# Transformer block with dilated attention, convolution branch and routed mixture of experts

A Trainium2 kernel in raw Bass, and a series of changes to it. Each change is traced through the code, then its result is given.

The kernel mixes dilated attention with a convolution branch, applies a layer norm, routes each token to two of 16 experts and normalises again. The expert part runs in blocks of up to 128 token rows: Pool gathers rows into `xe` and scatters `ye`, the tensor engine runs `gate_up` and `down`, and the scalar and vector engines split weights and rows into a high and a low part. Block `i` runs its gate and up products beside the down products of block `i - 1`. The first blocks have fixed experts, while `block_table` on the vector engine writes `eti`, which holds the expert of each extra block and the extra block count, and raises `tables`. All order between engines comes from semaphores with counted thresholds, among them `sel_blk`, `idx_ready`, `xe_T`, `chunk_used`, `lo_ready` and `ye_ready`.

## The inputs

The reference program's inputs, by name, type and shape:

~~~text
x: float32 [1, 512, 1024]
w_in: float32 [1, 1024, 5376]
w_attn_out: float32 [1, 256, 1024]
w_conv_out: float32 [1, 512, 1024]
w_o: float32 [1, 1024, 1024]
conv_w: float32 [1, 31, 512]
conv_b: float32 [1, 512]
conv_ln_g: float32 [1, 512]
conv_ln_b: float32 [1, 512]
ln_mix_g: float32 [1, 1024]
ln_mix_b: float32 [1, 1024]
expert_w_gate_up: float32 [1, 16, 1024, 2048]
expert_w_down: float32 [1, 16, 1024, 1024]
ln_ffn_g: float32 [1, 1024]
ln_ffn_b: float32 [1, 1024]
router_w: float32 [1024, 16]
rel_bias: float32 [32, 12]
~~~

## The kernel

This version passes the check below. Parts that the changes do not touch are left out, as marked.

~~~python
from contextlib import ExitStack
import math
import numpy as np
import concourse.bass as bass
from concourse import mybir
F32 = mybir.dt.float32
F32R = mybir.dt.float32r
I32 = mybir.dt.int32
ALU = mybir.AluOpType
ACT = mybir.ActivationFunctionType
AX = mybir.AxisListType
P = 128
D = 1024
S = 512
NT = S // P
KT = D // P
HD = 64
NG = 3
DIL = (1, 4, 16)
HPG = 4
GW = HPG * HD
AW = NG * GW
CW = D // 2
CT = CW // P
TAPS = 31
NBUCKET = 32
MAXDIST = 2048
NE = 16
EG = 4
FF = D
IN_COLS = 3 * AW + 2 * CW + 2 * D
ALPHA = 2.0 ** 0.25
EPS = 1e-5
NEG = -1.0e30
GTW = 384
CH = 2048
CC = CH // KT
RM, HM = 3, 2
RE, HE = 12, 3
GU, DN = 8, 4
MAXBLK = 24
TAB = 32
def mixer_chunks():
    q0, k0, v0, u0, g0 = 0, AW, 2 * AW, 3 * AW, 3 * AW + 2 * CW
    out = []
    for half in range(2):
        out += [("in", u0 + half * CC), ("in", u0 + CW + half * CC)]
    for g in range(NG):
        out += [("in", q0 + g * GW), ("in", k0 + g * GW), ("in", v0 + g * GW)]
    out += [("in", g0 + D + c * CC) for c in range(4)]
    out += [("in", g0 + c * CC) for c in range(4)]
    out += [("conv", 0), ("conv", 1), ("attn", 0)]
    out += [("o", c) for c in range(4)]
    return out
CHUNKS = mixer_chunks()
NM = len(CHUNKS)
U_STEPS = range(0, 8)
QKV_STEPS = range(8, 26)
G1_STEPS = range(26, 34)
G0_STEPS = range(34, 42)
CONV_STEPS = range(42, 50)
ATTN_STEPS = range(50, 58)
UNITS = NG * NT
UNIT_STEP = [14 + u if u < 4 else 20 + u - 4 if u < 8 else 26 + u - 8 for u in range(UNITS)]
STEP_UNIT = {s: u for u, s in enumerate(UNIT_STEP)}
def chunk_of_step(s):
    if s < 42:
        return s // 2, s % 2 == 0, s % 2 == 1
    if s < 50:
        return 21 + (s - 42) // 4, (s - 42) % 4 == 0, (s - 42) % 4 == 3
    return 23, s == 50, s == 57
# ... lines 72 to 86 left out
CONV_PLAN = conv_plan()
STEP_END = [s for s in range(58) if chunk_of_step(s)[2]]
def tokens(row, g, i):
    return row[..., i * P:(i + 1) * P] if g == 0 else row[..., i::4]
def build(nc, x, w_in, w_attn_out, w_conv_out, w_o, conv_w, conv_b, conv_ln_g, conv_ln_b,
# ... lines 92 to 94 left out
    with ctx:
        base = (nc.sbuf_base + 63) // 64 * 64
        KB = 1024
        def at(name, shape, dt, kb):
            return nc.alloc_sbuf_tensor_at(name, shape, dt, offset=base + int(kb * KB)).ap()
        def sem(name):
            return ctx.enter_context(nc.semaphore(name))
# ... lines 102 to 130 left out
        RAW_KB = (32, 40, 48, 160, 176.5, 144, 152, 0, 8, 16, 24, 184.5)
# ... lines 132 to 147 left out
        def tiny(name, shape, dt=F32):
            n = int(np.prod(shape[1:])) * 4
            t = at(name, shape, dt, small[0])
            small[0] += (n + 31) // 32 * 32 / KB
            return t
# ... lines 153 to 201 left out
        ps = ctx.enter_context(nc.psum_tensor("ps", [P, 8, S], F32)).ap()
        gtab = nc.dram_tensor("gtab", [NG * HPG, P, GTW], F32).ap()
        x1d = nc.dram_tensor("x1d", [S, D], F32).ap()
        yd = nc.dram_tensor("yd", [2 * S, D], F32).ap()
# ... lines 206 to 237 left out
        bv, idv, sel_blk, idx_mm, idx_ready, xe_in, xe_T, xeh_ready, xel_ready = (
            sem(n) for n in ("bv", "idv", "sel_blk", "idx_mm", "idx_ready", "xe_in", "xe_T", "xeh_ready", "xel_ready"))
        silu_done, he_ready, he_T, heh_ready, hel_ready, ye_ready, y_out = (
            sem(n) for n in ("silu_done", "he_ready", "he_T", "heh_ready", "hel_ready",
# ... lines 242 to 257 left out
        def mixer_source(n):
            kind, c = CHUNKS[n]
            if kind == "in":
                return win_v[:, :, c:c + CC]
            if kind == "conv":
                return wco_v[:, :, c * 512:(c + 1) * 512]
            if kind == "attn":
                return wao_v
            return wo_v[:, 2 * c:2 * c + 2, :]
        def mixer_shape(tile, n):
            kind, _ = CHUNKS[n]
            k = {"in": KT, "conv": CT, "attn": 2, "o": 2}[kind]
            return tile.rearrange("p (k c) -> p k c", k=k)
        M_USES = [len(range(s, NM, RM)) for s in range(RM)] + [0] * (RE - RM)
        def landed(b, q):
            return b * 16 + 16 * (M_USES[q % RE] + q // RE + 1)
        block = ctx.enter_context(nc.Block())
        @block.sync
        def _(sp):
            def fetch(q, src):
                dst = raw_e[q % RE]
                if len(src.shape) == 3:
                    dst = dst.rearrange("p (k c) -> p k c", k=2)
                sp.dma_start(dst, src).then_inc(raw_in[q % RE], 16)
            def load(b, q, src):
                sp.wait_ge(lo_ready, b * 12 + (NM + q - RE + 1))
                fetch(q, src)
            def block_chunks(b, cur, prev):
                for c in range(GU):
                    load(b, GU + c, expert(wgu_v, cur)[c])
                for c in range(DN):
                    load(b, 2 * GU + c, expert(wdn_v, prev)[c])
            def expert(v, e):
                return v[e] if isinstance(e, int) else v[bass.ds(e, 1)].rearrange(
                    "a c p n -> (a c) p n" if len(v.shape) == 4 else "a c p k n -> (a c) p k n")
# ... lines 293 to 313 left out
            for c in range(GU):
# ... lines 315 to 319 left out
                else:
                    load(0, GU + c, wgu_v[1, c])
            for c in range(DN):
                load(0, 2 * GU + c, wdn_v[0, c])
            with sp.Fori(2, NE) as i:
                block_chunks(i - 1, i, i - 1)
            sp.wait_ge(tables, 1)
            nblk = sp.value_load(eti[0:1, TAB - 1:TAB], min_val=0, max_val=MAXBLK - 1 - NE) + NE
            with sp.If(nblk > NE):
                with sp.Fori(NE, nblk) as i:
                    cur = sp.value_load(eti[0:1, bass.ds(i, 1)], min_val=0, max_val=NE - 1)
                    prev = sp.value_load(eti[0:1, bass.ds(i - 1, 1)], min_val=0, max_val=NE - 1)
                    block_chunks(i - 1, cur, prev)
            final = sp.value_load(eti[0:1, bass.ds(nblk - 1, 1)], min_val=0, max_val=NE - 1)
            for c in range(DN):
                load(nblk - 1, GU + c, expert(wdn_v, final)[c])
            sp.wait_ge(lo_ready, nblk * 12 + (NM - RE + 6 + 1))
            for j, v in enumerate((ln_ffn_g, ln_ffn_b)):
                sp.dma_start(lnf[:, j], bass.AP(v.tensor, 0, [[0, P], [1, D]])).then_inc(lnf_in, 16)
            sp.wait_ge(y_out, nblk * 16)
            for t in range(NT):
                sp.dma_start(yt[t], yd_v[t]).then_inc(yt_in[t], 16)
# ... lines 342 to 349 left out
        def _(pool):
# ... lines 351 to 385 left out
                else:
                    pool.wait_ge(x1_last, 1)
                pool.dma_start(x1d_v[t], x1[:, t]).then_inc(x1_out, 16)
            pool.wait_ge(x1_out, 16 * NT)
            pool.memset(xe, 0.0).then_inc(xe_zero, 1)
            def gather(i):
                pool.wait_ge(idx_ready, i + 1)
                pool.sem_inc(gathers_begun, 1)
                pool.indirect_dma_start(xe, None, x1d, bass.IndirectOffsetOnAxis(gidx[:, 0:1], 0),
                                        bounds_check=S - 1, oob_is_err=False).then_inc(xe_in, 16)
            def scatter(i):
                pool.wait_ge(sidx_ready, i + 1)
                pool.wait_ge(ye_ready, i + 1)
                pool.sem_inc(scatters_begun, 1)
                pool.indirect_dma_start(yd, bass.IndirectOffsetOnAxis(sidx[:, 0:1], 0), ye, None,
                                        bounds_check=2 * S - 1, oob_is_err=False).then_inc(y_out, 16)
            pool.wait_ge(xe_zero, 1)
            gather(0)
            for i in range(2):
                pool.wait_ge(xe_T, i + 1)
                gather(i + 1)
            pool.wait_ge(tables, 1)
            nblk = pool.value_load(eti[0:1, TAB - 1:TAB], min_val=0, max_val=MAXBLK - 1 - NE) + NE
            with pool.Fori(2, nblk) as i:
                scatter(i - 2)
                pool.wait_ge(xe_T, i + 1)
                gather(i + 1)
            for k in (2, 1):
                scatter(nblk - k)
            pool.wait_ge(residual, 1)
            pool.wait_ge(lnf_in, 32)
            for t in range(1, NT + 1):
                if t < NT:
                    pool.wait_ge(fin_w, t)
                    pool.tensor_tensor(ot[t], yt[t][:, 0], x1[:, t], ALU.add).then_inc(fin_a, 1)
                if t >= 2:
                    pool.wait_ge(fin_s, t - 1)
                    pool.tensor_tensor(ot[t - 2], ot[t - 2], lnf[:, 1], ALU.add).then_inc(fin_ready, 1)
        @block.tensor
        def _(pe):
            def three(dst, a, b, c, d, first, last):
                pe.matmul(dst, a, c, start=first, stop=False)
                pe.matmul(dst, a, d, start=False, stop=False)
                return pe.matmul(dst, b, c, start=False, stop=last)
            pe.wait_ge(sq_in, 16)
# ... lines 431 to 436 left out
            def scores(u):
# ... lines 438 to 444 left out
                for a in range(2):
                    for m in range(2):
                        q = qk[a * HD:(a + 1) * HD, g % 2, 0, m]
                        k = qk[a * HD:(a + 1) * HD, g % 2, 1, m]
                        keys = k[:, (i - 1) * P:(i + 1) * P] if w > P else tokens(k, g, i)
                        mm = pe.matmul(ps[:, 2 + a, m * w:(m + 1) * w], tokens(q, g, i), keys, start=True, stop=True)
                mm.then_inc(att_s, 1)
            def transpose_probs(u):
# ... lines 453 to 479 left out
            for s in range(58):
                if s == 2:
# ... lines 482 to 489 left out
                    for g in range(NG):
                        pe.wait_ge(xl_ready, 6 + g)
                        pe.matmul(ps[0:HPG, 5 + g, 0:GTW],
                                  relb[:, HPG * g:HPG * (g + 1)],
                                  btab[:, g], start=True, stop=True).then_inc(gt_mm, 1)
                if s in STEP_UNIT:
                    scores(STEP_UNIT[s])
# ... lines 497 to 521 left out
                if s == 41:
                    pe.wait_ge(mixv, 10)
                    pe.wait_ge(c_silu, CT)
                    for m in range(2):
                        for g in range(NG):
                            pe.matmul(ps[:, 2 + NG * m + g], spair[:, m], lsT[:, g], start=True, stop=True
                                      ).then_inc(mix_F, 1)
                n, first, last = chunk_of_step(s)
# ... lines 530 to 581 left out
            def transpose_x1(t):
                if t < NT - 1:
                    pe.wait_ge(x1_ready, t + 1)
                else:
                    pe.wait_ge(x1_last, 1)
                for k in range(KT):
                    mm = pe.transpose(ps[:, 2 * t + k // 4, k % 4 * P:(k % 4 + 1) * P],
                                      x1[:, t, k * P:(k + 1) * P], ident)
                mm.then_inc(x1_T, 1)
# ... lines 591 to 614 left out
            def router_logits(t):
                pe.wait_ge(x1T_sb, t + 1)
                for k in range(KT):
                    mm = pe.matmul(ps[:, 2 * t, 0:NE], x1T[t % 2][:, k * P:(k + 1) * P], rw[:, k],
                                   start=(k == 0), stop=(k == KT - 1))
                mm.then_inc(logits, 1)
# ... lines 621 to 629 left out
            selv = sel.rearrange("p t e -> p (t e)")
            pe.matmul(ps[:, 1, 0:NT * NE], upper, selv, start=True, stop=True)
            pe.matmul(ps[:, 3, 0:NT * NE], ones, selv, start=True, stop=True).then_inc(rank_mm, 1)
            def lookup(i):
                pe.wait_ge(sel_blk, i + 1)
                for t in range(NT):
                    mm = pe.matmul(ps[:, 7, 0:2], pe_sel[:, t], blk[:, t, 0:2], start=(t == 0), stop=(t == NT - 1))
                mm.then_inc(idx_mm, 1)
            def transpose_rows(i):
                pe.wait_ge(xe_in, 16 * i + 16)
                for k in range(KT):
                    mm = pe.transpose(ps[:, 6 + k // 4, k % 4 * P:(k % 4 + 1) * P], xe[:, k * P:(k + 1) * P], ident)
                mm.then_inc(xe_T, 1)
            def gate_up(i, b, q0):
                pe.wait_ge(xel_ready, i + 1)
                pe.wait_ge(xeh_ready, i + 1)
                if q0:
                    pe.wait_ge(he_ready, i)
                for c in range(GU):
                    q = q0 + c
                    h_, l_ = hi_e[q % HE], lo_e[q % HE]
                    pe.wait_ge(lo_ready, b * 12 + (NM + q + 1))
                    for n, (rows, cols) in enumerate(((xeh, h_), (xeh, l_), (xel, h_))):
                        for k in range(4):
                            mm = pe.matmul(ps[:, k], rows[:, c], cols[:, k * 512:(k + 1) * 512],
                                           start=(c == 0 and n == 0), stop=(c == GU - 1 and n == 2))
                    mm.then_inc(chunk_used, 1)
                    if c == 1:
                        if q0:
                            pe.wait_ge(hel_ready, i)
                            pe.wait_ge(heh_ready, i)
                        lookup(i + 1)
                transpose_rows(i + 1)
            def down(i, b, q0, prev):
                pe.wait_ge(heh_ready, i + 1)
                pe.wait_ge(hel_ready, i + 1)
                if prev:
                    pe.wait_ge(ye_ready, i)
                for c in range(DN):
                    q = q0 + c
                    h_, l_ = hi_e[q % HE], lo_e[q % HE]
                    pe.wait_ge(lo_ready, b * 12 + (NM + q + 1))
                    for k in range(2):
                        for n, (rows, cols) in enumerate(((heh, h_), (heh, l_), (hel, h_))):
                            for half in range(2):
                                mm = pe.matmul(ps[:, 4 + half], rows[:, 2 * c + k],
                                               cols[:, k * D + half * 512:k * D + (half + 1) * 512],
                                               start=(c + k + n == 0), stop=(c == DN - 1 and k == 1 and n == 2))
                    mm.then_inc(chunk_used, 1)
            def transpose_hidden(i):
                pe.wait_ge(he_ready, i + 1)
                pe.wait_ge(xel_ready, i + 2)
                pe.wait_ge(xeh_ready, i + 2)
                for k in range(KT):
                    mm = pe.transpose(ps[:, 6 + k // 4, k % 4 * P:(k % 4 + 1) * P], he[:, k * P:(k + 1) * P], ident)
                mm.then_inc(he_T, 1)
            lookup(0)
            transpose_rows(0)
            gate_up(0, 0, 0)
            transpose_hidden(0)
            gate_up(1, 0, GU)
            down(0, 0, 2 * GU, False)
            transpose_hidden(1)
            pe.wait_ge(tables, 1)
            nblk = pe.value_load(eti[0:1, TAB - 1:TAB], min_val=0, max_val=MAXBLK - 1 - NE) + NE
            with pe.Fori(2, nblk) as i:
                gate_up(i, i - 1, GU)
                down(i - 1, i - 1, 2 * GU, True)
                transpose_hidden(i)
            down(nblk - 1, nblk - 1, GU, True)
        @block.scalar
        def _(act):
            def cut(n):
                act.wait_ge(raw_in[n % RM], 16 * (n // RM + 1))
                if HM <= n < 24 + HM:
                    act.wait_ge(proj_done, STEP_END[n - HM] + 1)
                elif n >= HM:
                    act.wait_ge(wo_used, n - HM - 23)
                act.activation(hi_m[n % HM], raw_m[n % RM], ACT.Copy).then_inc(hi_ready, 1)
            def deviation(t, wait, n, done):
                act.wait_ge(wait, n)
                act.activation(sd[:, t], mv[:, t, 1:2], ACT.Sqrt, bias=cst[:, 36:37]).then_inc(done, 1)
            for k in range(KT):
                act.wait_ge(xT_done, k + 1)
                act.activation(xh[:, k], ps[:, k], ACT.Copy).then_inc(xh_ready, 1)
                if k == 4:
                    cut(0)
# ... lines 717 to 742 left out
            def exponentials(u):
                g, i = divmod(u, NT)
                w = 2 * P if g == 0 and i > 0 else P
                act.wait_ge(s_max, u + 1)
                for a in range(2):
                    for m in range(2):
                        h = 2 * a + m
                        e = act.activation(sc[:, u % 2, a, m, 0:w], sc[:, u % 2, a, m, 0:w], ACT.Exp,
                                           bias=nmx[:, u, h:h + 1], accum_out=den[:, u, h:h + 1])
                e.then_inc(att_exp, 1)
            def probs_T(u):
                g, i = divmod(u, NT)
                w = 2 if g == 0 and i > 0 else 1
                act.wait_ge(att_t, u + 1)
                if u >= 1:
                    act.wait_ge(att_o, u)
                act.activation(pT[:, 0:w * S], ps[:, 4:4 + w].rearrange("p a c -> p (a c)"), ACT.Copy).then_inc(pt_evac, 1)
            def outputs_T(u):
                g, i = divmod(u, NT)
                act.wait_ge(att_o, u + 1)
                if u == 0:
                    act.wait_ge(cw_ready, 1)
                src = ps[:, 6, 0:2 * P].rearrange("p (m c) -> p m c", m=2)
                act.activation(tokens(oT[:, g], g, i), src, ACT.Copy).then_inc(o_evac, 1)
# ... lines 767 to 823 left out
            def cut_e(b, q):
                act.wait_ge(raw_in[q % RE], landed(b, q))
                if q >= HE:
                    act.wait_ge(chunk_used, b * 12 + (q - HE + 1))
                act.activation(hi_e[q % HE], raw_e[q % RE], ACT.Copy).then_inc(hi_ready, 1)
# ... lines 829 to 847 left out
            def two_banks(bank):
                return ps[:, bank:bank + 2].rearrange("p a c -> p (a c)")
            def rows_hi(i):
                act.wait_ge(xe_T, i + 1)
                act.activation(xeh.rearrange("p k c -> p (k c)"), two_banks(6), ACT.Copy).then_inc(xeh_ready, 1)
            def hidden_hi(i):
                act.wait_ge(he_T, i + 1)
                act.activation(heh.rearrange("p k c -> p (k c)"), two_banks(6), ACT.Copy).then_inc(heh_ready, 1)
            def output(i, b, q):
                act.wait_ge(chunk_used, b * 12 + (q + 1))
                if not (isinstance(i, int) and i == 0):
                    act.wait_ge(y_out, i * 16)
                act.activation(ye, two_banks(4), ACT.Copy).then_inc(ye_ready, 1)
            def body(i, b, q0, n_chunks, skip=0, prev=True, prev2=True):
                for c in range(skip, n_chunks):
                    cut_e(b, q0 + c)
                    if c == (2 if n_chunks > DN else 0) and prev:
                        hidden_hi(i - 1)
                    if c == 2 and prev2:
                        output(i - 2, b, q0 - 1)
                    if c == min(GU + 2, n_chunks - 1) and n_chunks > DN:
                        act.wait_ge(chunk_used, b * 12 + (q0 + GU))
                        act.activation(he, two_banks(0), ACT.Silu).then_inc(silu_done, 1)
                        rows_hi(i + 1)
            rows_hi(0)
            body(0, 0, 0, GU, skip=HE, prev=False, prev2=False)
            body(1, 0, GU, GU + DN, prev2=False)
            act.wait_ge(tables, 1)
            nblk = act.value_load(eti[0:1, TAB - 1:TAB], min_val=0, max_val=MAXBLK - 1 - NE) + NE
            body(2, 1, GU, GU + DN)
            with act.Fori(3, nblk) as i:
                body(i, i - 1, GU, GU + DN)
            body(nblk, nblk - 1, GU, DN)
            output(nblk - 1, nblk - 1, GU + DN - 1)
            for t in range(NT):
                if t + 1 < NT:
                    act.wait_ge(yt_in[t + 1], 16)
                    act.activation(yt[t + 1][:, 0], yt[t + 1][:, 0], ACT.Copy, scale=gwt[:, 0, t + 1:t + 2]
                                   ).then_inc(fin_w, 1)
                deviation(t, fv, 4 * t + 4, fsd)
                if t + 1 < NT:
                    act.wait_ge(frstd, 3 * t + 3)
                    act.wait_ge(lgv, t + 1)
                    act.activation(ot[t], ot[t], ACT.Copy, scale=rstd[:, t]).then_inc(fin_s, 1)
        @block.vector
        def _(dve):
            def cut(n):
                dve.wait_ge(hi_ready, n + 1)
                dve.tensor_tensor(lo_m[n % HM], raw_m[n % RM], hi_m[n % HM].bitcast(F32), ALU.subtract).then_inc(lo_ready, 1)
            def inverse(t, root, done):
                r = rstd[:, t]
                dve.tensor_scalar(nw[:, t], mv[:, t, 1:2], EPS, None, ALU.add).then_inc(newton, 1)
                dve.wait_ge(root, t + 1)
                dve.reciprocal(r, sd[:, t]).then_inc(newton, 1)
                newton_at[0] += 2
                dve.wait_ge(newton, newton_at[0])
                dve.scalar_tensor_tensor(nw[:, t], nw[:, t], r, r, ALU.mult, ALU.mult).then_inc(done, 1)
                dve.wait_ge(done, 3 * t + 1)
                dve.tensor_scalar(nw[:, t], nw[:, t], -0.5, 1.5, ALU.mult, ALU.add).then_inc(done, 1)
                dve.wait_ge(done, 3 * t + 2)
                dve.tensor_tensor(r, r, nw[:, t], ALU.mult).then_inc(done, 1)
            newton_at = [0]
            conv_at = [0]
            def conv(ops):
                for j, k in ops:
# ... lines 913 to 915 left out
                    if k == 0:
                        dve.wait_ge(glu_done, j + 1)
                        dve.wait_ge(cw_ready, 1)
                        dve.wait_ge(pad_zero, 1)
                        dve.tensor_scalar(cacc[:, j], src, w, cwt[:, j, TAPS:TAPS + 1], ALU.mult, ALU.add).then_inc(conv_op, 1)
                    else:
                        dve.wait_ge(conv_op, t - 1)
                        dve.scalar_tensor_tensor(cacc[:, j], src, w, cacc[:, j], ALU.mult, ALU.add).then_inc(conv_op, 1)
                    conv_at[0] += 1
            dve.memset(hg[:, :, 0:TAPS - 1], 0.0).then_inc(pad_zero, 1)
# ... lines 926 to 931 left out
            def add_bias(u):
# ... lines 933 to 943 left out
                dve.wait_ge(s_add, u + 1)
                dve.tensor_reduce(nmx[:, u].rearrange("p (a m) -> p a m", a=2), dst, AX.X, ALU.max, negate=True
                                  ).then_inc(s_max, 1)
            def normalise(u):
                g, i = divmod(u, NT)
                w = 2 * P if g == 0 and i > 0 else P
                dve.wait_ge(att_exp, u + 1)
                dve.reciprocal(rden[:, u], den[:, u]).then_inc(r_den, 1)
                dve.wait_ge(r_den, u + 1)
                v = sc[:, u % 2, :, :, 0:w]
                r = rden[:, u].rearrange("p (a m) -> p a m", a=2).unsqueeze(3).to_broadcast([P, 2, 2, w])
                dve.tensor_tensor(v, v, r, ALU.mult).then_inc(att_p, 1)
            mix_at = [0]
            def mix(ins):
                mix_at[0] += 1
                ins.then_inc(mixv, 1)
                dve.wait_ge(mixv, mix_at[0])
            def merge_lo(d):
                dve.wait_ge(m_hi, d + 1)
                dve.tensor_tensor(xl[:, d], sg1[:, d], xh[:, d].bitcast(F32), ALU.subtract).then_inc(m_ready, 1)
            for s in range(59):
                n, first, last = chunk_of_step(min(s, 57))
                if 1 <= s <= 8 and (s - 1) % 4 >= 2:
                    c = (s - 1) // 4 * 2 + (s - 1) % 4 - 2
                    dve.wait_ge(glu_sig, c + 1)
                    dve.tensor_tensor(hg[:, c, TAPS - 1:], ps[:, s - 3], glu[:, c % 2], ALU.mult).then_inc(glu_done, 1)
                if s in STEP_UNIT:
                    add_bias(STEP_UNIT[s])
# ... lines 972 to 987 left out
                if s == 35:
# ... lines 989 to 993 left out
                    for t in range(NT):
                        inverse(t, csd, crstd)
                        dve.wait_ge(crstd, 3 * t + 3)
                        dve.tensor_scalar(ctm[:, t], ps[:, 4 + t], mv[:, t, 0:1], rstd[:, t, 0:1], ALU.subtract, ALU.mult
                                          ).then_inc(cnorm, 1)
                if s == 37:
                    mix(dve.tensor_tensor(mxT, lsT[:, 0], lsT[:, 1], ALU.max))
                    mix(dve.tensor_tensor(mxT, mxT, lsT[:, 2], ALU.max))
                    mix(dve.tensor_tensor(lsT, lsT, mxT.unsqueeze(1).to_broadcast([HPG, NG, S]), ALU.subtract))
                    dve.wait_ge(mix_exp, 1)
                    mix(dve.tensor_tensor(mxT, lsT[:, 0], lsT[:, 1], ALU.add))
                    mix(dve.tensor_tensor(mxT, mxT, lsT[:, 2], ALU.add))
                    mix(dve.reciprocal(mxT, mxT))
                    mix(dve.tensor_tensor(lsT, lsT, mxT.unsqueeze(1).to_broadcast([HPG, NG, S]), ALU.mult))
                if s == 39:
                    for j in range(CT):
                        dve.wait_ge(c_hi, j + 1)
                        dve.tensor_tensor(cl[:, j], csil[:, j % 2], ch[:, j].bitcast(F32), ALU.subtract).then_inc(c_ready, 1)
                if s == 41:
                    for m in range(2):
                        for g in range(NG):
                            dve.wait_ge(mix_F, NG * m + g + 1)
                            dve.tensor_tensor(oT[:, g, m], oT[:, g, m], ps[:, 2 + NG * m + g], ALU.mult).then_inc(mixc, 1)
                        dve.wait_ge(mixc, 4 * m + 3)
                        dve.tensor_tensor(oT[:, 0, m], oT[:, 0, m], oT[:, 1, m], ALU.add).then_inc(mixc, 1)
# ... lines 1019 to 1023 left out
                if 43 <= s <= 50:
                    if s == 43:
                        dve.wait_ge(sig1, 1)
                    dve.wait_ge(proj_done, s)
                    dve.tensor_tensor(sg1[:, s - 43], sg1[:, s - 43], ps[:, (s - 1) % 2], ALU.mult).then_inc(mcv, 1)
                if s in (43, 47, 52):
                    cut(n + 1)
                if s >= 51:
# ... lines 1032 to 1034 left out
                    dve.wait_ge(proj_done, s)
                    dve.tensor_tensor(sg0[:, d], sg0[:, d], ps[:, d], ALU.mult).then_inc(mga, 1)
                    dve.wait_ge(mga, d + 1)
                    dve.wait_ge(mcv, d + 1)
# ... lines 1039 to 1046 left out
            def centre(t, rows, par, chain, done):
                dve.wait_ge(chain, 4 * t + 4)
                dve.scalar_tensor_tensor(rows, rows, mv[:, t, 0:1], par[:, 0], ALU.subtract, ALU.mult).then_inc(done, 1)
            def scale(t, rows, par, centred, inv, done):
                dve.wait_ge(centred, t + 1)
                dve.wait_ge(inv, 3 * t + 3)
                dve.scalar_tensor_tensor(rows, rows, rstd[:, t, 0:1], par[:, 1], ALU.mult, ALU.add).then_inc(done, 1)
            def moments(t, rows, chain, at):
                dve.wait_ge(chain, at)
                for h in range(2):
                    dve.bn_stats(stats[:, t, h], rows[:, h * 512:(h + 1) * 512]).then_inc(chain, 1)
                dve.wait_ge(chain, at + 2)
                dve.bn_aggr(mv[:, t], stats[:, t]).then_inc(chain, 1)
            dve.wait_ge(ln_in, 32)
            dve.wait_ge(xr_in, 16)
            for t in range(NT):
                dve.wait_ge(wo_done, t + 1)
                dve.scalar_tensor_tensor(x1[:, t], x1[:, t], ALPHA,
                                         ps[:, 2 * t:2 * t + 2].rearrange("p a c -> p (a c)"),
                                         ALU.mult, ALU.add).then_inc(lnv, 1)
                moments(t, x1[:, t], lnv, 4 * t + 1)
                centre(t, x1[:, t], lnm, lnv, gv)
                inverse(t, lsd, lrstd)
            scale(NT - 1, x1[:, NT - 1], lnm, gv, lrstd, x1_last)
            def cut_e(b, q):
                dve.wait_ge(hi_ready, b * 12 + (NM + q + 1))
                dve.tensor_tensor(lo_e[q % HE], raw_e[q % RE], hi_e[q % HE].bitcast(F32), ALU.subtract).then_inc(lo_ready, 1)
            cut_e(0, 0)
            rv_at = [0]
            def link(ins):
                rv_at[0] += 1
                ins.then_inc(rv, 1)
                dve.wait_ge(rv, rv_at[0])
            def over_e(v):
                return v.unsqueeze(2).to_broadcast([P, NT, NE])
            dve.wait_ge(small_in, 80)
            dve.wait_ge(logits, NT)
            lgp = ps[:, 0:8, 0:NE].rearrange("p (t a) e -> p t a e", a=2)[:, :, 0]
            link(dve.tensor_reduce(c4[:, 0], lgp, AX.X, ALU.max))
            link(dve.tensor_tensor(pr, lgp, over_e(c4[:, 0]), ALU.subtract))
            dve.wait_ge(r_exp, 1)
            link(dve.tensor_reduce(c4[:, 1], pr, AX.X, ALU.add))
            link(dve.reciprocal(c4[:, 1], c4[:, 1]))
            link(dve.tensor_tensor(pr, pr, over_e(c4[:, 1]), ALU.mult))
            p4 = pr.rearrange("p t (g e) -> p (t g) e", e=4)
            link(dve.tensor_tensor(s6[:, :, 0:3], p4[:, :, 0:3], p4[:, :, 1:4], ALU.add))
            link(dve.tensor_tensor(s6[:, :, 3:5], p4[:, :, 0:2], p4[:, :, 2:4], ALU.add))
            link(dve.tensor_tensor(s6[:, :, 5:6], p4[:, :, 0:1], p4[:, :, 3:4], ALU.add))
            link(dve.tensor_reduce(gsc.rearrange("p t g -> p (t g)"), s6, AX.X, ALU.max))
            def first_best(out_, vals, best, cand, n, ids, row):
                bc = lambda v: v.unsqueeze(2).to_broadcast([P, NT, n])
                link(dve.tensor_reduce(c4[:, row], vals, AX.X, ALU.max))
                link(dve.tensor_tensor(cand, vals, bc(c4[:, row]), ALU.is_ge))
                link(dve.scalar_tensor_tensor(cand, cand, -100.0, ids.unsqueeze(1).to_broadcast([P, NT, n]),
                                              ALU.mult, ALU.add))
                link(dve.tensor_reduce(c4[:, best], cand, AX.X, ALU.min))
                link(dve.tensor_tensor(out_, cand, bc(c4[:, best]), ALU.is_equal))
            ids16, ids4 = cst[:, 0:16], cst[:, 24:28]
            first_best(ohg, gsc, 3, gcd, EG, ids4, 2)
            og = ohg.rearrange("p t g -> p (t g)").unsqueeze(2).to_broadcast([P, NT * EG, 4])
            v16 = lambda v: v.rearrange("p t (g e) -> p (t g) e", e=4)
            link(dve.tensor_tensor(v16(t16a), p4, og, ALU.mult))
            link(dve.tensor_tensor(v16(t16a), v16(t16a), og, ALU.add))
            link(dve.tensor_scalar(t16a, t16a, -1.0, None, ALU.add))
            first_best(oh1, t16a, 3, t16b, NE, ids16, 4)
            link(dve.scalar_tensor_tensor(t16a, oh1, -4.0, t16a, ALU.mult, ALU.add))
            first_best(oh2, t16a, 3, t16b, NE, ids16, 5)
            link(dve.tensor_tensor(c4[:, 6], c4[:, 4], c4[:, 5], ALU.add))
            link(dve.reciprocal(c4[:, 6], c4[:, 6]))
            link(dve.tensor_tensor(gwt, c4[:, 4:6], c4[:, 6:7].to_broadcast([P, 2, NT]), ALU.mult))
            link(dve.tensor_tensor(sel, oh1, oh2, ALU.add))
            dve.engine_nop().then_inc(sel_ready, 1)
            vte = vt.rearrange("p e t c -> p t e c")
            link(dve.tensor_copy(vte[:, :, :, 0], cst[:, 16:20].unsqueeze(2).to_broadcast([P, NT, NE])))
            link(dve.tensor_tensor(vte[:, :, :, 1], oh2, cst[:, 20:24].unsqueeze(2).to_broadcast([P, NT, NE]), ALU.add))
            dve.wait_ge(rank_mm, 1)
            in_tile = ps[:, 3, 0:NT * NE].rearrange("p (t e) -> p t e", t=NT)
            link(dve.tensor_copy(cum, in_tile))
            for t in range(1, NT):
                link(dve.tensor_tensor(cum[:, t], cum[:, t], cum[:, t - 1], ALU.add))
            link(dve.tensor_tensor(t16a, ps[:, 1, 0:NT * NE].rearrange("p (t e) -> p t e", t=NT), cum, ALU.add))
            link(dve.tensor_tensor(t16a, t16a, in_tile, ALU.subtract))
            link(dve.scalar_tensor_tensor(t16a, t16a, 1.0, sel, ALU.add, ALU.mult))
            link(dve.tensor_scalar(vte[:, :, :, 2], t16a, -1.0, None, ALU.add))
            link(dve.memset(bbase, 0.0))
            def block_table():
                cnt = cum[:, NT - 1]
                link(dve.tensor_scalar(xtr, cnt, float(P), None, ALU.is_gt))
                for b in (2, 3):
                    link(dve.scalar_tensor_tensor(xtr, cnt, float(b * P), xtr, ALU.is_gt, ALU.add))
                link(dve.tensor_copy(cs[:, 0], xtr))
                src = 0
                for sh in (1, 2, 4, 8):
                    link(dve.tensor_copy(cs[:, 1 - src, 0:sh], cs[:, src, 0:sh]))
                    link(dve.tensor_tensor(cs[:, 1 - src, sh:], cs[:, src, sh:], cs[:, src, :NE - sh], ALU.add))
                    src = 1 - src
                link(dve.tensor_tensor(cs[:, 1 - src], cs[:, src], xtr, ALU.subtract))
                ends, starts = cs[:, src], cs[:, 1 - src]
                js = cst[:, 28:36].unsqueeze(2).to_broadcast([P, 8, NE])
                row = lambda v: v.unsqueeze(1).to_broadcast([P, 8, NE])
                link(dve.tensor_tensor(ov, js, row(ends), ALU.is_lt))
                link(dve.tensor_tensor(ov2, js, row(starts), ALU.is_ge))
                link(dve.tensor_tensor(ov, ov, ov2, ALU.mult))
                link(dve.tensor_tensor(ov2, js, row(starts), ALU.subtract))
                link(dve.scalar_tensor_tensor(ov2, ov2, 1.0, ov, ALU.add, ALU.mult))
                link(dve.memset(etf, 0.0))
                link(dve.tensor_reduce(bbase[:, NE:NE + 8], ov2, AX.X, ALU.add))
                link(dve.tensor_scalar(bbase[:, NE:NE + 8], bbase[:, NE:NE + 8], float(P), None, ALU.mult))
                link(dve.tensor_tensor(ov, ov, row(ids16), ALU.mult))
                link(dve.tensor_reduce(etf[:, NE:NE + 8], ov, AX.X, ALU.add))
                link(dve.tensor_copy(etf[:, 0:NE], ids16))
                link(dve.tensor_copy(etf[:, TAB - 1:TAB], ends[:, NE - 1:NE]))
                dve.tensor_copy(eti, etf).then_inc(tables, 1)
            bv_at = [0]
            def select(i, static):
                if static:
                    e = i
                else:
                    e = dve.value_load(eti[0:1, bass.ds(i, 1)], min_val=0, max_val=NE - 1)
                dve.tensor_copy(blk, vt[:, bass.ds(e, 1)].rearrange("p a t c -> p (a t) c")).then_inc(bv, 1)
                dve.wait_ge(bv, i * 2 + 1)
                dve.tensor_scalar(blk[:, :, 2], blk[:, :, 2], bbase[:, bass.ds(i, 1)], None, ALU.subtract).then_inc(bv, 1)
                dve.wait_ge(bv, i * 2 + 2)
                for t in range(NT):
                    ins = dve.tensor_scalar(pe_sel[:, t], iota, blk[:, t, 2:3], None, ALU.is_equal)
                ins.then_inc(sel_blk, 1)
            def indices(i):
                dve.wait_ge(idx_mm, i + 1)
                dve.tensor_copy(idf, ps[:, 7, 0:2]).then_inc(idv, 1)
                dve.wait_ge(idv, i * 3 + 1)
                dve.tensor_scalar(idz, idf, 0.0, 8192.0, ALU.is_equal, ALU.mult).then_inc(idv, 1)
                dve.wait_ge(idv, i * 3 + 2)
                dve.scalar_tensor_tensor(idf, idf, -1.0, idz, ALU.add, ALU.add).then_inc(idv, 1)
                dve.wait_ge(idv, i * 3 + 3)
                dve.tensor_copy(orow[:, bass.ds(i, 1)], idf[:, 1:2])
                dve.tensor_copy(gidx, idf[:, 0:1]).then_inc(idx_ready, 1)
                dve.wait_ge(idx_ready, i + 1)
            def output_rows(i):
                if not (isinstance(i, int) and i == 0):
                    dve.wait_ge(y_out, i * 16)
                dve.tensor_copy(sidx, orow[:, bass.ds(i, 1)]).then_inc(sidx_ready, 1)
            def rows_lo(i):
                dve.wait_ge(xeh_ready, i + 1)
                dve.tensor_tensor(xel.rearrange("p k c -> p (k c)"), ps[:, 6:8].rearrange("p a c -> p (a c)"),
                                  xeh.bitcast(F32).rearrange("p k c -> p (k c)"), ALU.subtract).then_inc(xel_ready, 1)
            def hidden_lo(i):
                dve.wait_ge(heh_ready, i + 1)
                dve.tensor_tensor(hel.rearrange("p k c -> p (k c)"), ps[:, 6:8].rearrange("p a c -> p (a c)"),
                                  heh.bitcast(F32).rearrange("p k c -> p (k c)"), ALU.subtract).then_inc(hel_ready, 1)
            def body(i, b, q0, n_chunks, skip=0, prev=True, prev2=True):
                for c in range(skip, n_chunks):
                    cut_e(b, q0 + c)
                    if n_chunks > DN and c == max(1, skip):
                        select(i + 1, isinstance(i, int))
                    if c == (2 if n_chunks > DN else 0) and prev:
                        hidden_lo(i - 1)
                    if c == 2 and prev2:
                        output_rows(i - 2)
                    if n_chunks > DN and c == 4:
                        indices(i + 1)
                    if c == min(GU + 2, n_chunks - 1) and n_chunks > DN:
                        dve.wait_ge(silu_done, i + 1)
                        dve.tensor_tensor(he, he, ps[:, 2:4].rearrange("p a c -> p (a c)"), ALU.mult).then_inc(he_ready, 1)
                        rows_lo(i + 1)
            select(0, True)
            indices(0)
            for m in range(1, HE):
                cut_e(0, m)
            rows_lo(0)
            block_table()
            body(0, 0, 0, GU, skip=HE, prev=False, prev2=False)
            body(1, 0, GU, GU + DN, prev2=False)
            body(2, 1, GU, GU + DN)
            dve.wait_ge(tables, 1)
            nblk = dve.value_load(eti[0:1, TAB - 1:TAB], min_val=0, max_val=MAXBLK - 1 - NE) + NE
            with dve.Fori(3, nblk) as i:
                body(i, i - 1, GU, GU + DN)
            body(nblk, nblk - 1, GU, DN)
            output_rows(nblk - 1)
            dve.wait_ge(x1_out, 16 * NT)
            dve.tensor_scalar(x1, x1, ALPHA, None, ALU.mult).then_inc(residual, 1)
            dve.wait_ge(residual, 1)
            dve.wait_ge(lnf_in, 32)
            for t in range(NT):
                o = ot[t]
                dve.wait_ge(yt_in[t], 16)
                if t == 0:
                    dve.scalar_tensor_tensor(o, yt[t][:, 0], gwt[:, 0, t:t + 1], x1[:, t], ALU.mult, ALU.add
                                             ).then_inc(fin_0, 1)
                    dve.wait_ge(fin_0, 1)
                else:
                    dve.wait_ge(fin_a, t)
                dve.scalar_tensor_tensor(o, yt[t][:, 1], gwt[:, 1, t:t + 1], o, ALU.mult, ALU.add).then_inc(fv, 1)
                moments(t, o, fv, 4 * t + 1)
                centre(t, o, lnf, fv, lgv)
                inverse(t, fsd, frstd)
            scale(NT - 1, ot[NT - 1], lnf, lgv, frstd, fin_last)
def bucket(dist):
    exact = NBUCKET // 2
    if dist < exact:
        return dist
    v = np.log(np.float32(dist) / np.float32(exact)) / np.float32(math.log(MAXDIST / exact)) * np.float32(NBUCKET - exact)
    return min(exact + int(v), NBUCKET - 1)
# ... lines 1250 to 1279 left out
_INS = ["x", "w_in", "w_attn_out", "w_conv_out", "w_o", "conv_w", "conv_b", "conv_ln_g", "conv_ln_b",
        "ln_mix_g", "ln_mix_b", "expert_w_gate_up", "expert_w_down", "ln_ffn_g", "ln_ffn_b", "router_w", "rel_bias"]
def kernel(**inputs):
    import concourse.bacc as bacc
    from concourse.bass_utils import run_bass_kernel_spmd
    nc = bacc.Bacc("TRN2", target_bir_lowering=False, num_devices=1)
    sq, tb = constants()
    arrays, args = {}, []
    for name, a in [(n, inputs[n]) for n in _INS] + [("c_square", sq), ("c_bucket", tb)]:
        a = np.ascontiguousarray(a)
        arrays[f"in_{name}"] = a
        args.append(nc.dram_tensor(f"in_{name}", a.shape, mybir.dt.from_np(a.dtype), kind="ExternalInput").ap())
    args.append(nc.dram_tensor("out_0", (1, S, D), F32, kind="ExternalOutput").ap())
# ... lines 1293 to 1296 left out
~~~

## The check

Each version is built for the chip and then run in the instruction-level simulator with its race detector on. The run must end, and the outputs must be finite and agree with the reference within bounds. A version can fail by a data race (a PSUM bank conflict among them), a semaphore race, a deadlock, NaN or inf, wrong values, a read of memory that it has not written, or a refusal by the build. The simulator fills memory that was never written with NaN and refuses most reads of bytes that still belong to an earlier tile.

## Change 1, to the kernel above

This one passes the check and is taken as given; a later change starts from it.

~~~diff
--- before.py
+++ after.py
@@ -404,9 +404,12 @@
             for i in range(2):
                 pool.wait_ge(xe_T, i + 1)
                 gather(i + 1)
+            scatter(0)
+            pool.wait_ge(xe_T, 3)
+            gather(3)
             pool.wait_ge(tables, 1)
             nblk = pool.value_load(eti[0:1, TAB - 1:TAB], min_val=0, max_val=MAXBLK - 1 - NE) + NE
-            with pool.Fori(2, nblk) as i:
+            with pool.Fori(3, nblk) as i:
                 scatter(i - 2)
                 pool.wait_ge(xe_T, i + 1)
                 gather(i + 1)
~~~

## Change 2, on top of change 1

~~~diff
--- before.py
+++ after.py
@@ -693,9 +693,12 @@
             gate_up(1, 0, GU)
             down(0, 0, 2 * GU, False)
             transpose_hidden(1)
+            gate_up(2, 1, GU)
+            down(1, 1, 2 * GU, True)
+            transpose_hidden(2)
             pe.wait_ge(tables, 1)
             nblk = pe.value_load(eti[0:1, TAB - 1:TAB], min_val=0, max_val=MAXBLK - 1 - NE) + NE
-            with pe.Fori(2, nblk) as i:
+            with pe.Fori(3, nblk) as i:
                 gate_up(i, i - 1, GU)
                 down(i - 1, i - 1, 2 * GU, True)
                 transpose_hidden(i)
@@ -875,9 +878,9 @@
             rows_hi(0)
             body(0, 0, 0, GU, skip=HE, prev=False, prev2=False)
             body(1, 0, GU, GU + DN, prev2=False)
+            body(2, 1, GU, GU + DN)
             act.wait_ge(tables, 1)
             nblk = act.value_load(eti[0:1, TAB - 1:TAB], min_val=0, max_val=MAXBLK - 1 - NE) + NE
-            body(2, 1, GU, GU + DN)
             with act.Fori(3, nblk) as i:
                 body(i, i - 1, GU, GU + DN)
             body(nblk, nblk - 1, GU, DN)
@@ -1114,9 +1117,6 @@
             first_best(oh1, t16a, 3, t16b, NE, ids16, 4)
             link(dve.scalar_tensor_tensor(t16a, oh1, -4.0, t16a, ALU.mult, ALU.add))
             first_best(oh2, t16a, 3, t16b, NE, ids16, 5)
-            link(dve.tensor_tensor(c4[:, 6], c4[:, 4], c4[:, 5], ALU.add))
-            link(dve.reciprocal(c4[:, 6], c4[:, 6]))
-            link(dve.tensor_tensor(gwt, c4[:, 4:6], c4[:, 6:7].to_broadcast([P, 2, NT]), ALU.mult))
             link(dve.tensor_tensor(sel, oh1, oh2, ALU.add))
             dve.engine_nop().then_inc(sel_ready, 1)
             vte = vt.rearrange("p e t c -> p t e c")
@@ -1132,6 +1132,10 @@
             link(dve.scalar_tensor_tensor(t16a, t16a, 1.0, sel, ALU.add, ALU.mult))
             link(dve.tensor_scalar(vte[:, :, :, 2], t16a, -1.0, None, ALU.add))
             link(dve.memset(bbase, 0.0))
+            def gate_weights():
+                link(dve.tensor_tensor(c4[:, 6], c4[:, 4], c4[:, 5], ALU.add))
+                link(dve.reciprocal(c4[:, 6], c4[:, 6]))
+                link(dve.tensor_tensor(gwt, c4[:, 4:6], c4[:, 6:7].to_broadcast([P, 2, NT]), ALU.mult))
             def block_table():
                 cnt = cum[:, NT - 1]
                 link(dve.tensor_scalar(xtr, cnt, float(P), None, ALU.is_gt))
@@ -1213,13 +1217,14 @@
                         rows_lo(i + 1)
             select(0, True)
             indices(0)
+            gate_weights()
             for m in range(1, HE):
                 cut_e(0, m)
             rows_lo(0)
-            block_table()
             body(0, 0, 0, GU, skip=HE, prev=False, prev2=False)
             body(1, 0, GU, GU + DN, prev2=False)
             body(2, 1, GU, GU + DN)
+            block_table()
             dve.wait_ge(tables, 1)
             nblk = dve.value_load(eti[0:1, TAB - 1:TAB], min_val=0, max_val=MAXBLK - 1 - NE) + NE
             with dve.Fori(3, nblk) as i:
~~~

The change peels block 2 on the tensor engine, moves the scalar engine's `body(2, 1, GU, GU + DN)` ahead of its `tables` wait, calls `block_table` after the first three vector bodies, and computes `gwt` in `gate_weights` after `indices(0)`. Two things are to be checked: whether blocks 0 to 2 complete on every engine without `tables`, and whether `c4`, `cum` and `bbase` hold the needed values at each later use.

`tables` now rises after vector `body(2, 1, GU, GU + DN)`. That body needs `xeh_ready` 4, hence `xe_T` 4 from `transpose_rows(3)` in `gate_up(2, 1, GU)`, hence Pool's `gather(3)`, and `chunk_used` 29 from chunk 0 of `down(1, 1, 2 * GU, True)`. The tensor engine runs both calls ahead of its `tables` wait, the scalar engine its block 2, and Pool already has `scatter(0)` and `gather(3)` there. SP fetches these weights in `sp.Fori(2, NE)`, also ahead of its wait. `select(3, True)` uses a static index. Blocks 0 to 2 need no `eti`, and its one write raises `tables` to the 1 that every load awaits.

`first_best` writes `c4[:, 4]` and `c4[:, 5]`; `select(0, True)` and `indices(0)` write `blk`, `pe_sel` and index tiles. `gate_weights` therefore reads both rows complete, and its `link` waits finish `gwt` before any body. `block_table` reads the totals that the linked prefix sums left in `cum`. `bbase` is zeroed by a linked memset; selects 0 to 3 read columns 0 to 3, and `block_table` fills 16 to 23 before the dynamic selects.

Verdict: it passes the check.

Result: the version passed the check.

## Change 3, on top of change 2

~~~diff
--- before.py
+++ after.py
@@ -1221,6 +1221,7 @@
             for m in range(1, HE):
                 cut_e(0, m)
             rows_lo(0)
+            block_table()
             body(0, 0, 0, GU, skip=HE, prev=False, prev2=False)
             body(1, 0, GU, GU + DN, prev2=False)
             body(2, 1, GU, GU + DN)
~~~

The change adds a `block_table()` call after `rows_lo(0)` on the vector engine and keeps the call after `body(2, 1, GU, GU + DN)`. Two things are to be checked: whether a `tables` count of 1 guarantees that `eti` stays unwritten while other engines load from it, and whether `cum` and `bbase` hold what `block_table` and `select` expect at each of their calls.

`block_table` ends with `dve.tensor_copy(eti, etf).then_inc(tables, 1)`. The added call raises `tables` to 1, and the kept call writes `eti` again and raises it to 2. The tensor engine passes `pe.wait_ge(tables, 1)` on the first and loads `eti` behind `transpose_hidden(2)`. The vector engine's last tie to the tensor engine before the second call is `cut_e(1, 19)`, whose scalar cut awaits `chunk_used` 12 + 17 = 29. Three gate passes give 24 and `down(0, ...)` gives 4, so 29 is chunk 0 of `down(1, 1, 2 * GU, True)`. The load stands three chunks and eight transposes later. The second call waits only on `rv`, so its write of `eti` is unordered against that load: a data race.

The vector engine's own `value_load` also passes on the first count, but it follows this write, which is met first.

`cum` is only read, and the selects of blocks 1 to 3 use `bbase` columns below 16. Both calls store equal integers, so a chip would load the right count; the ordering rule is what breaks.

Verdict: it fails with a data race.

Result: the version failed with a data race.

~~~text
RaceCondition: Single-core race (core 0)
WRITE(eti_151) without proper synchronization with prior op READ(eti_151) which is PE_sequencer instruction #2354, but this WRITE is only synchronized with PE_sequencer instructions through #2308.
Prior Instruction I-3278 :  PE TensorLoad wait:S[tables]>=1 out=[R[PE_tmp_load_eti_151_3277]] in=[dt.int32@eti_151_set+31:[[32, 1], [1, 1]]] 
Current Instruction I-5335 : DVE TensorCopy wait:S[rv]>=93 out=[dt.int32@eti_151_set:[[32, 128], [1, 32]]] in=[dt.float32@etf_150_set:[[32, 128], [1, 32]]]  update:S[tables]++1
~~~

## Change 4, on top of change 2

~~~diff
--- before.py
+++ after.py
@@ -1217,14 +1217,15 @@
                         rows_lo(i + 1)
             select(0, True)
             indices(0)
-            gate_weights()
             for m in range(1, HE):
                 cut_e(0, m)
             rows_lo(0)
+            select(1, True)
+            block_table()
+            gate_weights()
             body(0, 0, 0, GU, skip=HE, prev=False, prev2=False)
             body(1, 0, GU, GU + DN, prev2=False)
             body(2, 1, GU, GU + DN)
-            block_table()
             dve.wait_ge(tables, 1)
             nblk = dve.value_load(eti[0:1, TAB - 1:TAB], min_val=0, max_val=MAXBLK - 1 - NE) + NE
             with dve.Fori(3, nblk) as i:
~~~

The change places `select(1, True)`, `block_table()` and `gate_weights()` after `rows_lo(0)`, ahead of the vector bodies, and removes the latter two from their former places. Two things are to be checked: whether each `sel_blk` count that `lookup` awaits covers its own block's `pe_sel` and `blk`, unwritten while read, and whether the `bv` thresholds in `select` order the instructions of every call.

`select(1, True)` now follows `rows_lo(0)`, and `body(0, 0, 0, GU, skip=HE, ...)` still calls `select(i + 1, ...)` at `c == max(1, skip)`, which is 3. Block 1 is selected twice, and `sel_blk` goes 1, 2, 3. `lookup(1)` stands behind chunk 1 in `gate_up(0, 0, 0)` and awaits 2, so the first selection releases it to read `pe_sel` and `blk[:, t, 0:2]`. The second opens with `dve.tensor_copy(blk, ...)`. Ahead of it, `cut_e(0, 3)` hangs on a scalar cut that awaits `chunk_used` 1, which is chunk 0 alone. The wait that shows `lookup(1)` finished, `idx_mm` 2 in `indices(1)`, comes at `c == 4`. The copy therefore writes `blk` unordered against the matmuls of `lookup(1)`: a data race.

Each `select` adds 2 to `bv`. The first `select(1)` leaves 4, so the second's thresholds of 3 and 4 are already met, and its subtract follows its copy with no wait. The Trainium skill's VectorE page calls such a same-engine read unsafe. This second fault lies behind the copy, which is met first.

Verdict: it fails with a data race.

Result: the version failed with a data race.

~~~text
RaceCondition: Single-core race (core 0)
WRITE(blk_152) without proper synchronization with prior op READ(blk_152) which is PE instruction #1848, but this WRITE is only synchronized with PE instructions through #1835.
Prior Instruction I-2797 :  PE Matmult wait:S[sel_blk]>=2 out=[dt.float32@ps_set+3584:[[4096, 128], [1, 2]]] in=[dt.float32@blk_152_set:[[12, 128], [1, 2]], dt.float32@pe_sel_99_set:[[512, 128], [1, 128]]] start_tensor_calc=True stop_tensor_calc=False tile_size=(128, 128) tile_position=(0, 0) 
Current Instruction I-5166 : DVE TensorCopy out=[dt.float32@blk_152_set:[[12, 128], [1, 12]]] in=[dt.float32@vt_143_set+12:[[192, 128], [1, 12]]]  update:S[bv]++1
~~~
